# A change to a kernel

A Trainium2 kernel in raw Bass. Each change is traced through the code before it is run; then its result is given, and at the end why.

## The inputs

From the reference program:

~~~python
D_MODEL = 1024
BATCH = 1
SEQ = 256
DEPTH = 1
CHUNK = 64
CONV_WIDTH = 1024
CONV_K = 3
SSM_WIDTH = 512
SSM_GROUP = 16
SSM_GROUPS = SSM_WIDTH // SSM_GROUP
SSM_STATE = 64
DT_MIN = 1e-3
DT_MAX = 1e-1
N_BRANCHES = 2
IN_COLS = 3 * CONV_WIDTH + SSM_WIDTH + N_BRANCHES * D_MODEL
N_EXPERT_GROUPS = 4
EXPERTS_PER_GROUP = 8
N_EXPERTS = N_EXPERT_GROUPS * EXPERTS_PER_GROUP
EXPERT_FF = 512
TOP_K_INNER = 2
EPS = 1e-6
kernel_name = "hybrid_conv_s5_hiermoe_block"
_drawn_inputs = setup_inputs
def setup_inputs(seed: int = 0) -> dict:
    key = jax.random.key(seed)
    ks = jax.random.split(key, 24)
    f32 = jnp.float32
    nrm = lambda k, shape, scale: jax.random.normal(k, shape, f32) * scale
    L_, D = DEPTH, D_MODEL
    G, N, H = SSM_GROUPS, SSM_STATE, SSM_GROUP
    return {
        "x": nrm(ks[0], (BATCH, SEQ, D), 1.0),
        "norm_mix": 1.0 + nrm(ks[1], (L_, D), 0.01),
        "w_in": nrm(ks[2], (L_, D, IN_COLS), D ** -0.5),
        "conv_w": nrm(ks[3], (L_, CONV_K, 1, CONV_WIDTH), CONV_K ** -0.5),
        "conv_b": nrm(ks[4], (L_, CONV_WIDTH), 0.01),
        "w_conv_out": nrm(ks[5], (L_, CONV_WIDTH, D), CONV_WIDTH ** -0.5),
        "ssm_a_re": -0.5 + nrm(ks[6], (L_, G, N), 0.01),
        "ssm_a_im": jnp.pi * jnp.arange(N, dtype=f32)[None, None, :] + nrm(ks[7], (L_, G, N), 0.01),
        "ssm_log_dt": jax.random.uniform(ks[8], (L_, G), f32, math.log(DT_MIN), math.log(DT_MAX)),
        "ssm_b_re": nrm(ks[9], (L_, G, N, H), (2 * H) ** -0.5),
        "ssm_b_im": nrm(ks[10], (L_, G, N, H), (2 * H) ** -0.5),
        "ssm_c_re": nrm(ks[11], (L_, G, H, N), (2 * N) ** -0.5),
        "ssm_c_im": nrm(ks[12], (L_, G, H, N), (2 * N) ** -0.5),
        "ssm_d": nrm(ks[13], (L_, SSM_WIDTH), 1.0),
        "w_glu_a": nrm(ks[14], (L_, SSM_WIDTH, D), SSM_WIDTH ** -0.5),
        "w_glu_b": nrm(ks[15], (L_, SSM_WIDTH, D), SSM_WIDTH ** -0.5),
        "gate_bias": nrm(ks[16], (L_, N_BRANCHES, D), 0.01),
        "w_o": nrm(ks[17], (L_, D, D), D ** -0.5),
        "norm_ffn": 1.0 + nrm(ks[18], (L_, D), 0.01),
        "w_route_group": nrm(ks[19], (L_, D, N_EXPERT_GROUPS), D ** -0.5),
        "b_route_group": nrm(ks[20], (L_, N_EXPERT_GROUPS), 0.01),
        "w_route_expert": nrm(ks[21], (L_, D, N_EXPERTS), D ** -0.5),
        "b_route_expert": nrm(ks[22], (L_, N_EXPERTS), 0.01),
        "w_gate": nrm(jax.random.fold_in(ks[23], 0), (L_, N_EXPERTS, D, EXPERT_FF), D ** -0.5),
        "w_up": nrm(jax.random.fold_in(ks[23], 1), (L_, N_EXPERTS, D, EXPERT_FF), D ** -0.5),
        "w_down": nrm(jax.random.fold_in(ks[23], 2), (L_, N_EXPERTS, EXPERT_FF, D), EXPERT_FF ** -0.5),
        "norm_final": 1.0 + nrm(jax.random.fold_in(ks[23], 3), (D,), 0.01),
    }
def setup_inputs(seed=0):
    import zlib
    import numpy as np
    out = dict(_drawn_inputs(seed))
    spreads = {}
    factors = {'conv_b': 3.541,
     'ssm_a_re': 64.0,
     'ssm_log_dt': 16.452,
     'ssm_b_re': 25.32,
     'ssm_b_im': 17.075,
     'ssm_c_im': 12.059,
     'gate_bias': 8.0,
     'norm_ffn': 2.712,
     'b_route_group': 3.612,
     'b_route_expert': 8.0,
     'norm_final': 34.49,
     'ssm_a_im': 4.196,
     'ssm_c_re': 8.0}
    for name, (base, spread) in spreads.items():
        noise = np.random.default_rng([zlib.crc32(name.encode()), seed]).standard_normal(out[name].shape)
        drawn = base * np.exp(spread * noise) if base else spread * noise
        out[name] = __import__('jax').numpy.asarray(drawn.astype(out[name].dtype))
    for name, factor in factors.items():
        out[name] = (out[name] * factor).astype(out[name].dtype)
    return out
~~~

## The kernel

This version passes the check below. Parts that the changes do not touch are left out, as marked.

~~~python
from contextlib import ExitStack
import concourse.bass as bass
from concourse import mybir
D = 1024
T = 256
P = 128
KD = D // P
TB = T // P
SSM = 512
YB = SSM // P
GROUPS, STATE, GH = 32, 64, 16
ST = GROUPS * STATE // P
# ... lines 13 to 16 left out
UNIT = 4096
# ... lines 18 to 27 left out
def expert_units_in_order():
    units = [(0, "pair", w) for w in range(8)] + [(0, "rows", c) for c in range(KF)]
    for pk in range(1, PACKS):
        units += [(pk, what, e) for what in ("gate", "up") for e in range(PACK)]
# ... lines 32 to 35 left out
UNITS = expert_units_in_order()
UNSELECTED = 1.0e4
TWO_PI = 6.283185307179586
PI_HI, PI_MID = 6.28125, 0.0019350051879882812
PI_LO = TWO_PI - PI_HI - PI_MID
ROUNDER = 12582912.0
PI_CLAMP = 3.1415925
EULER = 2.718281828459045
MASKED = -1.0e30
# ... lines 45 to 51 stand in the diff
    for j in range(KD):
        mains += [("x", j), ("b", j)]
        mains += [("ga", j - GATE_LAG)] if j >= GATE_LAG else []
        mains += [("c", j)]
        mains += [("gb", j - GATE_LAG)] if j >= GATE_LAG else []
# ... lines 57 to 70 stand in the diff
    i32 = mybir.dt.int32
    bf16 = mybir.dt.bfloat16
    ALU = mybir.AluOpType
    ACT = mybir.ActivationFunctionType
    AX = mybir.AxisListType
    SCHEDULE = mixer_schedule()
    ctx = ExitStack()
    with ctx:
        def sb(name, shape, dt=f32):
# ... lines 80 to 86 left out
        s5c = sb("s5c", [P, 16, ST])
        dt_t = sb("dt_t", [P, ST])
        eul = sb("eul", [P, ST])
        par_i = sb("par_i", [P, 1], i32)
        par = sb("par", [P, 2])
        ptmp = sb("ptmp", [P, 2, ST, 8])
# ... lines 93 to 105 left out
        def region(name, n):
            flat = sb(name, [P, n])
            def view(at, *shape):
                size = 1
                for d in shape:
                    size *= d
                assert at + size <= n
                names = "abcd"[:len(shape)]
                form = f"p ({' '.join(names)}) -> p {' '.join(names)}"
                return flat[:, at:at + size].rearrange(form, **dict(zip(names, shape)))
            return view
        x_region = region("x_region", UNIT)
# ... lines 118 to 125 stand in the diff
        square_sum = ring[:, MIX_RING, KD * T:KD * T + 2 * T]
        diag = ring[:, MIX_RING, KD * T + 2 * T:KD * T + 3 * T].rearrange("p (b t) -> p b t", b=TB)
        rstd_row = ring[:, MIX_RING, KD * T + 3 * T:KD * T + 4 * T]
# ... lines 129 to 135 stand in the diff
        x_raw = m_region(0, KD, T)
        mixed = m_region(0, KD, T)
        y_sb = m_region(0, D)
        actT = m_region(D, KF, P)
        z_region = region("z_region", KD * T)
        bld = z_region(0, 2, ST, GH)
        btmp = z_region(512, 4, ST, GH)
        cld = z_region(1536, 2, YB, STATE)
        z_sb = z_region(0, KD, T)
# ... lines 145 to 149 left out
        uT = u_region(0, YB, T)
        g_ffn = u_region(0, D)
        y_region = region("y_region", D)
        yT = y_region(0, YB, T)
        g_fin = y_region(0, D)
        conv_region = region("conv_region", 8 * T + 8)
        xs = conv_region(0, 2, T)
        v_sb = conv_region(2 * T, 2, T + 2)
        ct = conv_region(4 * T + 4, 2, T)
# ... lines 159 to 169 left out
        BT = s5_region(0, YB, 2, P)
        CT = s5_region(1024, 2, YB, P)
        sprod = s5_region(2048, 2, 2, T)
        lowT = s5_region(3072, 2, ST, 16)
        highT = s5_region(3584, 2, ST, 16)
# ... lines 175 to 178 left out
        bank = [ctx.enter_context(nc.psum_tensor(f"bank{i}", [P, 512], f32)) for i in range(8)]
# ... lines 180 to 210 left out
        u_ready = sem("u_ready")
# ... lines 212 to 218 left out
        bt_ready = sem("bt_ready")
        ct_ready = sem("ct_ready")
        rot_ready = sem("rot_ready")
        bu_psum = sem("bu_psum")
        bu_used = sem("bu_used")
        q_ready = sem("q_ready")
        s_ready = sem("s_ready")
        q_used = sem("q_used")
        ypre_ready = sem("ypre_ready")
        y_ready = sem("y_ready")
        xbc_psum = sem("xbc_psum")
        xs_ready = sem("xs_ready")
        z_ready = sem("z_ready")
        ya_psum = sem("ya_psum")
        ya_ready = sem("ya_ready")
# ... lines 234 to 236 left out
        gb_ready = sem("gb_ready")
# ... lines 238 to 288 left out
        slots += list(zip((extra0, extra1, extra2), extra_in))
        def slot_of(v):
            return SLOT_ORDER[v % len(SLOT_ORDER)]
        def units_before(pk, what=None):
            return sum(p < pk or (p == pk and what is not None and w in what) for p, w, _ in UNITS)
# ... lines 294 to 299 left out
        def mix_loaded(eng, u):
            eng.wait_ge(loaded[u % MIX_RING], 16 * transfers_to(u % MIX_RING, range(u + 1)))
        def w8(u):
            return mix_slot(u).rearrange("p (k n) -> p k n", k=KD)
        def w4(u):
            return mix_slot(u).rearrange("p (k n) -> p k n", k=4)
        U_U, U_PARTS, U_CO, U_GLU, U_WO = 0, {"x": 1, "b": 2, "c": 3, "ga": 4, "gb": 5}, 11, (13, 15), (14, 16)
        def glu_half(u):
# ... lines 308 to 317 stand in the diff
                    x_sb[:, b, half].rearrange("p (q k) -> p q k", k=KD),
                    g_ffn[:, half].rearrange("p (q k) -> p q k", k=KD))
        GATHER_PARTS, GATHER_BANKS = ((0, 1), (2, 3, 4), (5, 6, 7)), (4, 6, 7)
        def gathered(part):
# ... lines 322 to 327 stand in the diff
            sp.dma_start(cols[:], columns[:]).then_inc(cols_in, 16)
            def first_piece(c):
                sp.dma_start(w8(U_U)[:, 2 * c:2 * c + 2, :].rearrange("p k n -> p (k n)"),
                             mix[U_U, :, 1024 * c:1024 * c + 1024]).then_inc(u_in[c], 16)
            for c in range(U_PIECES):
                sp.dma_start(x_raw[:, 2 * c:2 * c + 2, :].rearrange("p k t -> p (k t)"), x_columns[c]).then_inc(x_cols_in[c], 16)
                if c == 0:
                    first_piece(0)
            for c in range(1, U_PIECES):
                first_piece(c)
            for u in range(1, MIX_UNITS):
                if u == 1:
                    sp.dma_start(bld.rearrange("p i t h -> p (i t h)"), s5_b[:]).then_inc(b_in, 16)
                    sp.dma_start(cld.rearrange("p i b n -> p (i b n)"), s5_c[:]).then_inc(c_in, 16)
                if u == 5:
                    sp.dma_start(wr.rearrange("p k n -> p (k n)"), route_w[:]).then_inc(route_in, 16)
                    sp.dma_start(br[:], route_b[:]).then_inc(route_in, 16)
                if u >= MIX_RING:
                    sp.wait_ge(units_used, u - MIX_RING + 1)
                sp.dma_start(mix_slot(u), mix[u]).then_inc(loaded[u % MIX_RING], 16)
# ... lines 348 to 350 left out
            def expert_source(pk, what, part):
                if what == "pair":
                    return first[part]
                if what == "rows":
                    return first[8 + part] if pk == 0 else last_rows[part]
                if what == "half":
                    return last_halves[part]
                view = {"gate": gate_v, "up": up_v, "down": down_v}[what]
                return view[:, pk * PACK + part, :]
            def load_expert_unit(v):
                dst, landed = slots[slot_of(v)]
                src = expert_source(*UNITS[v])
                if v >= len(SLOT_ORDER):
                    sp.wait_ge(expert_units, v - len(SLOT_ORDER) + 1)
                elif slot_of(v) == RING + 2:
                    sp.wait_ge(residual_psum, 1)
                    sp.wait_ge(h2_ready, TB)
                elif slot_of(v) == MIX_RING:
                    sp.wait_ge(mixed_ready, KD)
                elif slot_of(v) < RING:
                    sp.wait_ge(units_used, last_mix_unit(slot_of(v)) + 1)
                sp.dma_start(dst[:, 0:src.shape[1]], src).then_inc(landed, 16)
            def over_load():
                with sp.Fori(1, ROUNDS) as rnd:
                    with sp.If(most_r > rnd * SLOTS):
                        with sp.Fori(0, PACKS) as it:
                            base = ((rnd - 1) * PACKS + it + 1) * PACK_UNITS
                            sp.wait_ge(over_units, base)
                            for w in range(PACK_UNITS):
                                e = w % PACK
                                view, landed = ((gate_v, over_gate), (up_v, over_up), (down_v, over_down))[w // PACK]
                                if w == 2 * PACK:
                                    sp.wait_ge(over_units, base + PACK)
                                sp.dma_start(slots[w % (2 * PACK)][0].rearrange("p (e n) -> p e n", e=1),
                                             view[:, bass.ds(it * PACK + e, 1), :]).then_inc(landed, 16)
            sp.wait_ge(s_ready, ST)
            sp.wait_ge(q_used, ST)
# ... lines 388 to 390 left out
            sp.wait_ge(most_ready, 1)
            most_r = sp.value_load(most[0:1, 0:1], min_val=0, max_val=T)
            with sp.If(most_r > SLOTS):
                sp.wait_ge(expert_units, before_last)
                over_load()
                sp.wait_ge(over_done, 1)
            for v in range(before_last, len(UNITS)):
                load_expert_unit(v)
            for b in range(TB):
                sp.wait_ge(out_dve, b + 1)
                sp.wait_ge(out_act, b + 1)
                sp.dma_start(out[0, b * P:(b + 1) * P, :], o_sb[:, b, :]).then_inc(stored, 16)
            sp.wait_ge(stored, 16 * TB)
        @block.gpsimd
        def _(pool):
            steps = [0]
            def link(ins):
                steps[0] += 1
                ins.then_inc(pool_step, 1)
                pool.wait_ge(pool_step, steps[0])
# ... lines 411 to 418 left out
            nc.gpsimd.tensor_tensor(dt_t[:], eul[:], cols[:, R_LOGDT:R_LOGDT + ST], ALU.pow).then_inc(dt_ready, 1)
            nc.gpsimd.memset(ones16[:], 1.0)
            nc.gpsimd.memset(zb, 0.0)
            nc.gpsimd.memset(v_sb, 0.0)
# ... lines 423 to 427 left out
            pool.wait_ge(expo_ready, 1)
            nc.gpsimd.tensor_tensor(s5c[:, 2, :], eul[:], s5c[:, 1, :], ALU.pow).then_inc(rho_ready, 1)
            pool.wait_ge(meansq, 1)
            nc.gpsimd.tensor_tensor(stat[:, 4:6], stat[:, 2:4], halfneg[:], ALU.pow).then_inc(rstd, 1)
            nc.gpsimd.affine_select(out=upper16[:], in_=ones[:], compare_op=ALU.is_gt, fill=0.0, base=0,
                                    pattern=[[1, P]], channel_multiplier=-1)
            nc.gpsimd.iota(from_end[:], pattern=[[-1, NE]], base=NE, channel_multiplier=0,
                           allow_small_or_imprecise_dtypes=True)
# ... lines 436 to 442 stand in the diff
            for t in range(ST):
                state_sums(t)
            def route_weights():
                pool.wait_ge(exp_ready, 2)
                link(nc.gpsimd.tensor_scalar(rs[:, 10, :], rs[:, 9, :], 1.0, None, ALU.add))
                pool.wait_ge(group_sum, 1)
                link(nc.gpsimd.tensor_tensor(rs[:, 12, :], rs[:, 10, :], rs[:, 11, :], ALU.mult))
                link(nc.gpsimd.tensor_tensor(rs[:, 13, :], rs[:, 12, :], minus_one[:], ALU.pow))
# ... lines 451 to 454 left out
                nc.gpsimd.tensor_tensor(weight, rt[:, :, 9, :], rt[:, :, 10, :], ALU.add).then_inc(weight_ready, 1)
# ... lines 456 to 466 left out
        def _(act):
            steps = [0]
            def link(ins):
                steps[0] += 1
                ins.then_inc(act_step, 1)
                act.wait_ge(act_step, steps[0])
            act.wait_ge(cols_in, 16)
            for k in range(KD):
                if k % 2 == 0:
                    act.wait_ge(x_cols_in[k // 2], 16)
                nc.scalar.activation(h_raw[:, k, :], x_raw[:, k, :], ACT.Copy,
# ... lines 478 to 481 left out
            act.wait_ge(row_psum, 1)
            nc.scalar.activation(rstd_row, bank[0][:, 0:T], ACT.Copy).then_inc(row_ready, 1)
            act.wait_ge(bt_psum, 1)
            for i in range(2):
                ins = nc.scalar.activation(BT[:, :, i, :], bank[4 + i][:].rearrange("p (b n) -> p b n", b=YB), ACT.Copy)
            ins.then_inc(bt_ready, 1)
            def main(what, n):
                if what == "x":
# ... lines 490 to 496 stand in the diff
                                         bias=cols[:, R_GATEB + n:R_GATEB + n + 1]).then_inc(ga_ready, 1)
                elif what == "gb":
# ... lines 499 to 515 stand in the diff
            act.dma_start(g_ffn, norm_ffn.to_broadcast([P, D])).then_inc(ffn_in, 16)
            for n in range(KD):
                act.wait_ge(glu_psum, 2 * n + 1)
                if n >= 2:
                    act.wait_ge(mixed_ready, n - 1)
                nc.scalar.activation(gate[:, n % 2, :], bank[2 * (n % 2)][:, 0:T], ACT.Sigmoid).then_inc(glu_sig, 1)
            act.wait_ge(glu_psum, 2 * KD)
            act.dma_start(g_fin, norm_final.unsqueeze(0).to_broadcast([P, D])).then_inc(fin_in, 16)
            for b in range(TB):
# ... lines 525 to 528 left out
            for k in EVEN_BANKS:
                act.wait_ge(h2T_psum, k - k % 2 + 2)
                nc.scalar.activation(hT[:, k, :], psum_half(8 + k), ACT.Copy).then_inc(hT_act, 1)
            act.wait_ge(h2T_psum, KD)
            act.wait_ge(rstd, 2)
            for b in range(TB):
                nc.scalar.activation(h2[:, b], h2[:, b], ACT.Copy, scale=stat[:, 4 + b:5 + b]).then_inc(h2_ready, 1)
# ... lines 536 to 542 left out
            def expert_pack(o, done, gate_used):
                for part in range(2):
                    if part == 1:
                        act.wait_ge(wselT_psum[o], done)
                        nc.scalar.activation(wselT, bank[5][:, 0:TB * P].rearrange("p (b t) -> p b t", b=TB),
                                             ACT.Copy).then_inc(wselT_ready[o], 1)
                    act.wait_ge(gather_psum[o], done * 3 - 2 + part)
                    nc.scalar.activation(*gathered(part), ACT.Copy).then_inc(xT_act[o], 1)
# ... lines 551 to 553 left out
                nc.scalar.activation(actT, bank[4][:].rearrange("p (c s) -> p c s", c=KF),
                                     ACT.Copy).then_inc(actT_ready[o], 1)
                act.wait_ge(down_psum[o], done * 2 - 1)
                nc.scalar.activation(y_sb[:, 0:512], bank[6][:], ACT.Copy).then_inc(y_act[o], 1)
# ... lines 558 to 584 left out
            for b in range(TB):
                act.wait_ge(rstd, 3 + b)
                nc.scalar.activation(o_sb[:, b, 0:512], o_sb[:, b, 0:512], ACT.Copy, scale=stat[:, 4 + b:5 + b]).then_inc(out_act, 1)
        @block.vector
        def _(dve):
            steps = [0]
            def link(ins):
                steps[0] += 1
                ins.then_inc(dve_step, 1)
                dve.wait_ge(dve_step, steps[0])
            V = nc.vector
            def mean_square():
                V.tensor_scalar(stat[:, 2:4], stat[:, 0:2], 1.0 / D, EPS, ALU.mult, ALU.add).then_inc(meansq, 1)
            def left_mean(b):
                V.tensor_scalar(stat[:, b:b + 1], stat[:, 6 + 2 * b:7 + 2 * b], 1.0 / D, EPS, ALU.mult, ALU.add).then_inc(left_ready, 1)
            def row_mean(b):
                V.tensor_scalar(stat[:, 2 + b:3 + b], stat[:, 7 + 2 * b:8 + 2 * b], 1.0 / D, stat[:, b:b + 1],
                                ALU.mult, ALU.add).then_inc(meansq, 1)
            for piece in range(U_PIECES):
# ... lines 604 to 606 left out
                if piece >= 1:
                    dve.wait_ge(square_step, 2 * piece)
                    V.tensor_tensor(square_sum, squares[:, 0] if piece == 1 else square_sum, squares[:, piece], ALU.add)\
# ... lines 610 to 612 left out
            are, aim = cols[:, R_ARE:R_ARE + ST], cols[:, R_AIM:R_AIM + ST]
# ... lines 614 to 617 left out
            link(V.tensor_scalar(c(7), c(3), 1.0 / TWO_PI, ROUNDER, ALU.mult, ALU.add))
            link(V.tensor_scalar(c(7), c(7), ROUNDER, None, ALU.subtract))
            for part in (PI_HI, PI_MID, PI_LO):
                link(V.scalar_tensor_tensor(c(3), c(7), -part, c(3), ALU.mult, ALU.add))
            V.tensor_scalar(c(4), c(3), PI_CLAMP, -PI_CLAMP, ALU.min, ALU.max).then_inc(angle_ready, 1)
            dve.wait_ge(square_psum, 1)
            V.tensor_scalar(stat[:, 2:4], bank[1][:, 0:TB], 1.0 / D, EPS, ALU.mult, ALU.add).then_inc(meansq, 1)
# ... lines 625 to 627 left out
            link(V.tensor_scalar(par[:, 0:1], par[:, 1:2], -1.0, 1.0, ALU.mult, ALU.add))
# ... lines 629 to 639 left out
            link(V.tensor_tensor(c(8), c(8), c(9), ALU.add))
# ... lines 641 to 643 left out
            link(V.tensor_scalar(c(6), c(6), -2.0, 1.0, ALU.mult, ALU.add))
# ... lines 645 to 650 left out
            link(V.tensor_tensor(c(12), c(12), c(13), ALU.add))
# ... lines 652 to 662 left out
            kr = c(14).unsqueeze(2).to_broadcast([P, ST, GH])
            ki = c(15).unsqueeze(2).to_broadcast([P, ST, GH])
# ... lines 665 to 668 left out
            for g in range(2):
                h = slice(64 * g, 64 * g + 64)
                V.tensor_tensor(zb[h, 0, :, GH * g:GH * g + GH], btmp[h, 0], btmp[h, 1], ALU.subtract)
                ins = V.tensor_tensor(zb[h, 1, :, GH * g:GH * g + GH], btmp[h, 2], btmp[h, 3], ALU.add)
            ins.then_inc(zb_ready, 1)
            for n in range(YB):
                dve.wait_ge(u_psum, n + 1)
                V.tensor_tensor(uT[:, n, :], bank[U_BANKS[n]][:, 0:T], rstd_row, ALU.mult).then_inc(u_ready, 1)
            def conv(j):
                s = j % 2
# ... lines 679 to 690 stand in the diff
            for tbl, first in ((lowT, None), (highT, lowT)):
                if first is None:
                    V.tensor_copy(power(0, 1, tbl), c(6).unsqueeze(2))
                    link(V.tensor_copy(power(1, 1, tbl), c(5).unsqueeze(2)))
                else:
                    conv(0)
                    r8, i8 = power(0, 8, first), power(1, 8, first)
                    V.tensor_tensor(ptmp[:, 0, :, 0:1], r8, r8, ALU.mult)
                    V.tensor_tensor(ptmp[:, 1, :, 0:1], i8, i8, ALU.mult)
# ... lines 700 to 702 left out
                while n < 16:
                    if n > 1:
# ... lines 705 to 711 left out
                        pr = power(0, n, tbl).to_broadcast([P, ST, m])
                        pi = power(1, n, tbl).to_broadcast([P, ST, m])
# ... lines 714 to 719 left out
                        link(V.tensor_tensor(tbl[:, 1, :, n + 1:2 * n], t0, t1, ALU.add))
                    n *= 2
            def rotations(b):
# ... lines 723 to 725 left out
                tmp = rtmp.rearrange("p t (h l) -> p t h l", l=16)
# ... lines 727 to 731 left out
                V.tensor_tensor(o[1], o[1], tmp, ALU.add).then_inc(rot_ready, 1)
                dve.wait_ge(rot_ready, b + 1)
            dve.wait_ge(dve_step, steps[0])
            dve.wait_ge(bt_psum, 2)
            for i, (src, scale) in enumerate(((6, 1.0), (7, -1.0))):
                ins = V.tensor_scalar(CT[:, i], bank[src][:].rearrange("p (b n) -> p b n", b=YB), scale, None, ALU.mult)
            ins.then_inc(ct_ready, 1)
            rotations(0)
            def s5_step(t):
                b, q = t // 4, t % 4
                cos, sin = rot[:, b % 2, 0, q, :], rot[:, b % 2, 1, q, :]
# ... lines 743 to 749 stand in the diff
                dve.wait_ge(bu_used, t + 1)
                zin, zst = turned[:, 0], turned[:, 1]
                V.tensor_tensor(zin[:, 0, :], turned[:, 0, 0, :], turned[:, 1, 1, :], ALU.add)
                link(V.tensor_tensor(zin[:, 1, :], turned[:, 0, 1, :], turned[:, 1, 0, :], ALU.subtract))
                rho = s5c[:, 2, t:t + 1].to_broadcast([P, T])
                V.tensor_tensor_scan(zst[:, 0, :], rho, zin[:, 0, :], 0.0, ALU.mult, ALU.add)
# ... lines 756 to 787 stand in the diff
                dve.wait_ge(glu_sig, n + 1)
                dve.wait_ge(glu_psum, 2 * n + 2)
                link(V.tensor_tensor(xs[:, 0, :], bank[2 * (n % 2) + 1][:, 0:T], gate[:, n % 2, :], ALU.mult))
                link(V.tensor_tensor(xs[:, 1, :], xs[:, 0, :], gate_b[:, n, :], ALU.mult))
                V.tensor_tensor(mixed[:, n, :], mixed[:, n, :], xs[:, 1, :], ALU.add).then_inc(mixed_ready, 1)
                dve.wait_ge(mixed_ready, n + 1)
            dve.wait_ge(ffn_in, 16)
            for b in range(TB):
                dve.wait_ge(x_in_s[b], 16)
                for h in range(2):
                    xs_h = x_sb[:, b, 512 * h:512 * h + 512]
                    dve.wait_ge(wo_psum, 2 * b + h + 1)
                    V.tensor_tensor(xs_h, bank[4 + 2 * b + h][:], xs_h, ALU.add).then_inc(x2_ready, 1)
# ... lines 801 to 825 left out
            for b in range(TB):
                r = stat[:, 4 + b:5 + b]
                ins = V.scalar_tensor_tensor(lg[:, b, :], logits[:, b, :], r, br[:], ALU.mult, ALU.add)
# ... lines 829 to 835 left out
            for b in range(TB):
                ins = V.tensor_tensor(rt[:, b, 6, :].rearrange("p (g e) -> p g e", g=NEG),
                                      lg[:, b, NEG:].rearrange("p (g e) -> p g e", g=NEG),
                                      rt[:, b, 4, 0:NEG].unsqueeze(2).to_broadcast([P, NEG, EG]), ALU.add)
# ... lines 840 to 842 left out
            link(V.scalar_tensor_tensor(rcol(6), rcol(7), 3.0 * MASKED, rcol(6), ALU.mult, ALU.add))
# ... lines 844 to 846 left out
            V.tensor_tensor(member[:], rcol(7), rcol(8), ALU.add).then_inc(member_ready, 1)
            dve.wait_ge(exp_ready, 1)
            V.tensor_reduce(rs[:, 11, :], rcol(1, NEG), AX.X, ALU.add).then_inc(group_sum, 1)
            dve.wait_ge(member_ready, 1)
            link(V.tensor_scalar(rcol(11), member[:], -UNSELECTED, UNSELECTED, ALU.mult, ALU.add))
            dve.wait_ge(rank_psum, 1)
            V.tensor_tensor(rank, rcol(11), bank[5][:, 0:2 * NE].rearrange("p (b n) -> p b n", b=TB), ALU.add).then_inc(rank_ready, 1)
# ... lines 854 to 870 left out
            def main_pack(pk):
                experts = slice(pk * PACK, (pk + 1) * PACK)
# ... lines 873 to 877 left out
            def over_experts():
                V.tensor_scalar(over_no, slot_no[:], float(SLOTS), None, ALU.add).then_inc(over_slots, 1)
                with dve.Fori(1, ROUNDS) as rnd:
                    with dve.If(most_r > rnd * SLOTS):
# ... lines 882 to 885 left out
                        V.tensor_scalar(over_no, over_no, float(SLOTS), None, ALU.add).then_inc(over_slots, 1)
# ... lines 887 to 894 left out
            def times_gain(b, h):
                half = slice(512 * h, 512 * h + 512)
# ... lines 897 to 914 left out
        def _(pe):
            pe.sem_inc(over_units, PACK_UNITS)
            MM = nc.tensor.matmul
            def keep_clock(to, n):
                for _ in range(n):
                    MM(bank[to][:, 0:P], ident[:], ident[:], start=True, stop=True)
# ... lines 921 to 923 left out
            def project(dst, w, n, rhs, done, kn=KD, arrives=None):
                for k in range(kn):
                    if arrives is not None:
                        pe.wait_ge(arrives, k + 1)
                    ins = MM(dst, w[:, k, n * P:(n + 1) * P], rhs[:, k, :], start=k == 0, stop=k == kn - 1)
                    if k == 0 and owed[0]:
                        ins.then_inc(units_used, owed[0])
                        owed[0] = 0
                return ins.then_inc(done, 1)
            for k in range(KD):
# ... lines 934 to 936 left out
                for n in range(YB):
                    ins = MM(bank[U_BANKS[n]][:, 0:T], w8(U_U)[:, k, n * P:(n + 1) * P], h_raw[:, k, :],
# ... lines 939 to 941 left out
                if k == 2:
                    pe.wait_ge(square_step, 2 * U_PIECES - 1)
                    for b in range(TB):
                        for i in range(2):
                            ins = MM(bank[1][:, b:b + 1], square_sum[:, i * T + b * P:i * T + b * P + P], ones[:, 0:1],
                                     start=i == 0, stop=i == 1)
                    ins.then_inc(square_psum, 1)
                if k == 4:
                    pe.wait_ge(diag_ready, 1)
                    for b in range(TB):
                        ins = MM(bank[0][:, b * P:(b + 1) * P], ones[:], diag[:, b, :], start=True, stop=True)
                    ins.then_inc(row_psum, 1)
            owed[0] += 1
            def state_matrices():
                pe.wait_ge(zb_ready, 1)
                for i in range(2):
                    for b in range(YB):
# ... lines 959 to 962 left out
                pe.wait_ge(u_ready, YB)
                for i in range(2):
                    for b in range(YB):
                        ins = nc.tensor.transpose(bank[6 + i][:, b * P:(b + 1) * P],
                                                  zc[:, i, b].rearrange("p g n -> p (g n)"), ident[:])
                ins.then_inc(bt_psum, 1)
            def main(what, n):
                if what == "co":
                    if n == 0:
# ... lines 972 to 1045 stand in the diff
                pe.wait_ge(mixed_ready, k + 1)
                mix_loaded(pe, U_WO[k // 4])
                for b in range(TB):
                    for h in range(2):
                        ins = MM(bank[4 + 2 * b + h][:], mixed[:, k, b * P:(b + 1) * P],
                                 w4(U_WO[k // 4])[:, k % 4, 512 * h:512 * h + 512], start=k == 0, stop=k == KD - 1)
                        if k == KD - 1:
                            ins.then_inc(wo_psum, 1)
# ... lines 1054 to 1060 stand in the diff
                for i in range(2):
                    project(bank[2 * (n % 2) + i][:, 0:T], glu_half(U_GLU[n // 4])[:, i], n % 4, yT, glu_psum, YB)
                if n == 3:
                    owed[0] += 1
                if n == KD - 1:
                    pe.wait_ge(glu_psum, 2 * KD)
                    pe.sem_inc(units_used, 1)
                if n >= 1:
                    project_out(n - 1)
# ... lines 1070 to 1084 left out
            for k in range(KD):
# ... lines 1086 to 1089 left out
                ins = MM(bank[4][0:N_LOGITS, 0:T], wr[:, k, :], hT[:, k, :], start=k == 0, stop=k == KD - 1)
            ins.then_inc(lgT_psum, 1)
            for b in range(TB):
                for h in range(2):
                    ins = MM(bank[2 * b + h][:], ident[:], x_sb[:, b, 512 * h:512 * h + 512], start=True, stop=True)
# ... lines 1095 to 1103 left out
            MM(bank[5][:, 0:NE], upper16[:], member[:, 0, :], start=True, stop=True)
            MM(bank[5][:, NE:2 * NE], ones16[:], member[:, 0, :], start=True, stop=False)
            MM(bank[5][:, NE:2 * NE], upper16[:], member[:, 1, :], start=False, stop=True)
            MM(bank[5][:, 2 * NE:3 * NE], ones16[:], member[:, 0, :], start=True, stop=False)
            MM(bank[5][:, 2 * NE:3 * NE], ones16[:], member[:, 1, :], start=False, stop=True).then_inc(rank_psum, 1)
# ... lines 1109 to 1116 left out
            def quarter(e):
                return slice(SLOTS * e, SLOTS * e + SLOTS)
            def gather(o, ks):
                for k in ks:
                    part = GATHER_PARTS.index(next(p for p in GATHER_PARTS if k in p))
                    at = (k - GATHER_PARTS[part][0]) * P
                    for b in range(TB):
                        ins = MM(bank[GATHER_BANKS[part]][:, at:at + P], h2[:, b, k, :],
# ... lines 1125 to 1142 left out
            def combine(o, done):
                for h in range(2):
                    pe.wait_ge((y_act, y_dve)[h][o], done)
                    for b in range(TB):
                        MM(bank[2 * b + h][:], wselT[:, b, :], y_sb[:, 512 * h:512 * h + 512],
                           start=False, stop=True, skip_group_check=True)
            def whole_gate_up(o, done, to, of_expert):
                for k in range(KD):
                    for e in range(PACK):
                        ins = MM(bank[to][quarter(e), :], xT[:, k, quarter(e)], of_expert[e][:, FF * k:FF * k + FF],
                                 start=k == 0, stop=k == KD - 1)
                ins.then_inc(up_psum[o], 1)
            def whole_down(o, done, of_expert):
                for h in range(2):
                    for c in range(KF):
                        for e in range(PACK):
                            ins = MM(bank[6 + h][quarter(e), :], actT[:, c, quarter(e)],
# ... lines 1160 to 1179 left out
            def first_pack():
                tokens_in(0, 1)
                pe.wait_ge(xT_act[0], 1)
                for w in range(8):
# ... lines 1184 to 1190 left out
                    for kk in range(2):
                        k = 2 * (w // 2) + kk
                        for e in range(PACK):
                            ins = MM(bank[4 + w % 2][quarter(e), :], xT[:, k, quarter(e)], wt[:, e, FF * kk:FF * kk + FF],
# ... lines 1195 to 1210 left out
            def down_rows(o, c, wt):
                for h in range(2):
                    for e in range(PACK):
                        ins = MM(bank[6 + h][quarter(e), :], actT[:, c, quarter(e)], wt[:, e, 512 * h:512 * h + 512],
# ... lines 1215 to 1219 left out
            def combine_part(h, b):
                ins = MM(bank[2 * b + h][:], wselT[:, b, :], y_sb[:, 512 * h:512 * h + 512],
                         start=False, stop=True, skip_group_check=True)
                ins.then_inc(moe_psum, 1)
            def last_down():
# ... lines 1225 to 1227 left out
                for h in range(2):
                    wt = expert_view(expert_loaded(first + KF - 1 + h), 512)
                    for e in range(PACK):
                        ins = MM(bank[6 + h][quarter(e), :], actT[:, KF - 1, quarter(e)], wt[:, e, :], start=False, stop=True)
# ... lines 1232 to 1266 left out
def laid_out(inputs):
# ... lines 1268 to 1271 left out
    log_dt = np.repeat(one["ssm_log_dt"].reshape(ST, 2).T, STATE, axis=0)
# ... lines 1273 to 1279 left out
    def glu(h):
        return np.concatenate([in_tiles(one[w][:, 512 * h:512 * h + 512], YB, 512) for w in ("w_glu_b", "w_glu_a")], axis=1)
# ... lines 1282 to 1286 left out
    s5_b = np.stack([one[b].reshape(ST, P, GH).transpose(1, 0, 2) for b in ("ssm_b_re", "ssm_b_im")], axis=1)
    s5_c = np.stack([one[c].reshape(YB, P, STATE).transpose(1, 0, 2) for c in ("ssm_c_re", "ssm_c_im")], axis=1)
# ... lines 1289 to 1304 left out
def kernel(**inputs):
# ... lines 1306 to 1310 left out
    for name, laid in laid_out(inputs).items():
        a = np.ascontiguousarray(laid)
        arrays[f"in_{name}"] = a
        args.append(nc.dram_tensor(f"in_{name}", a.shape, mybir.dt.from_np(a.dtype), kind="ExternalInput").ap())
    args.append(nc.dram_tensor("out_dram", (1, T, D), mybir.dt.float32, kind="ExternalOutput").ap())
# ... lines 1316 to 1318 left out
~~~

## The check

Each version is built for the chip and then run in the instruction-level simulator with its race detector on. The run must end, and the outputs must be finite and agree with the reference within bounds. A version can fail by a data race, a semaphore race, a deadlock, NaN or inf, wrong values, a read of memory that it has not written, or a refusal by the build. The simulator fills memory that was never written with NaN and refuses most reads of bytes that still belong to an earlier tile. The race detector takes semaphore waits and drains, with what follows from them, as order. Queue order serves between TensorE's matmuls and transposes, except in the row-tile case below; on another engine it does not order a compute instruction's write after an earlier compute instruction's read, whatever the distance. It also counts as data races, when nothing orders them, two engines on one PSUM bank and 32-partition quadrant, reads included; two matmuls from different row tiles of one tiling mode into one bank and quadrant; and two Pool instructions in which different Q7 cores both read or both write the same 16 partitions, the cores being counted from each operand's start partition. A wait on an engine's compute instruction covers its earlier compute instructions. Most reads of SBUF or PSUM bytes last written under another tensor's name are refused, padding included.

## Change 1, to the kernel above

~~~diff
--- before.py
+++ after.py
@@ -45,7 +45,7 @@
 R_GMIX, R_ARE, R_AIM, R_LOGDT, R_CONVW, R_CONVB, R_GATEB, R_SSMD, N_COLS = 0, 8, 24, 40, 56, 80, 88, 104, 108
 EVEN_BANKS, ODD_BANKS = (0, 1, 4, 5), (2, 3, 6, 7)
 N_LOGITS = NEG + NE
-S5_LAG = 2
+STATES_KEPT = 6
 GATE_LAG = 2
 def mixer_schedule():
     mains = []
@@ -57,14 +57,17 @@
     for n in range(KD - GATE_LAG, KD):
         mains += [("ga", n), ("gb", n)]
     mains += [("co", n) for n in range(KD)]
-    order, step = [], 0
+    behind = {7 + t * 9 // 4: ("step", t) for t in range(ST)}
+    products = dict(zip((22, 31, 40), (("ypre", b) for b in range(YB - 1))))
+    array = dict(zip((7, 15, 25, 34), (("bu", b) for b in range(YB))))
+    states = dict(zip((20, 26, 35, 45), (("out", b) for b in range(YB))))
+    order = []
     for g, main in enumerate(mains):
         order.append(main)
-        while step < ST + S5_LAG and g == 7 + step * 9 // 4:
-            order.append(("s5", step))
-            step += 1
-    assert step == ST + S5_LAG
-    return order
+        order += [table[g] for table in (array, states, behind, products) if g in table]
+        if g == 42:
+            order += [("gelu", b) for b in range(YB - 1)]
+    return order + [("ypre", YB - 1), ("gelu", YB - 1)]
 def block_kernel(nc, x_in, x_columns, columns, mix, s5_b, s5_c, norm_ffn, route_w, route_b, first, last_rows, last_halves,
                  w_gate, w_up, w_down, norm_final, out):
     f32 = mybir.dt.float32
@@ -118,8 +121,9 @@
         hT = x_region(TB * D, KD, T)
         x_sb = x_region(0, TB, D)
         h_raw = x_region(0, KD, T)
-        rtmp = x_region(0, 4, T)
+        rtmp = x_region(4 * T, 4, T)
         turned = x_region(4 * T, 2, 2, T)
+        s_more = x_region(0, 2, 2, T)
         extra2 = x_region(0, UNIT)
         gate_b = ring[:, MIX_RING, 0:KD * T].rearrange("p (k t) -> p k t", k=KD)
         squares = ring[:, MIX_RING, 0:KD * T].rearrange("p (c n) -> p c n", c=U_PIECES)
@@ -129,7 +133,7 @@
         h2_region = region("h2_region", TB * D)
         zb = h2_region(0, 2, ST, 2 * GH)
         zc = h2_region(D, 2, YB, 2, STATE)
-        s_sb = h2_region(0, 4, 2, T)
+        s_first = h2_region(0, 4, 2, T)
         h2 = h2_region(0, TB, KD, P)
         o_sb = h2_region(0, TB, D)
         m_region = region("m_region", KD * T)
@@ -308,10 +312,13 @@
             return mix_slot(u).rearrange("p (i k n) -> p i k n", i=2, k=4)
         def psum_half(i):
             return bank[i // 2][:, (i % 2) * T:(i % 2) * T + T]
+        ACT_BANK, Y_BANK, CO_BANKS = 0, 3, (0, 2, 1)
+        def conv_bank(j):
+            return 1 + j % 2
         def gate_bank(what, n):
-            if n + GATE_LAG < KD:
-                return 2 * (n % 2)
-            return 0 if what == "ga" else 2
+            return conv_bank(KD - 2) if what == "gb" and n + GATE_LAG >= KD else ACT_BANK
+        def co_bank(n):
+            return CO_BANKS[n % len(CO_BANKS)]
         def scaled_half(b, h):
             half = slice(512 * h, 512 * h + 512)
             return (h2[:, b, :, 64 * h:64 * h + 64].rearrange("p k q -> p q k"),
@@ -322,6 +329,9 @@
             ks = GATHER_PARTS[part]
             return (xT[:, ks[0]:ks[-1] + 1, :],
                     bank[GATHER_BANKS[part]][:, 0:len(ks) * P].rearrange("p (k s) -> p k s", k=len(ks)))
+        def state(t):
+            t %= STATES_KEPT
+            return s_first[:, t] if t < 4 else s_more[:, t - 4]
         block = ctx.enter_context(nc.Block())
         @block.sync
         def _(sp):
@@ -436,7 +446,7 @@
             nc.gpsimd.iota(slot_no[:], pattern=[[1, SLOTS]], base=0, channel_multiplier=0,
                            allow_small_or_imprecise_dtypes=True).then_inc(slots_moved, 1)
             def state_sums(t):
-                s, sp = s_sb[:, t % 4], sprod[:, t % 2]
+                s, sp = state(t), sprod[:, t % 2]
                 pool.wait_ge(q_ready, t + 1)
                 nc.gpsimd.tensor_tensor(s[:, 0, :], s[:, 0, :], sp[:, 1, :], ALU.subtract)
                 nc.gpsimd.tensor_tensor(s[:, 1, :], s[:, 1, :], sp[:, 0, :], ALU.add).then_inc(s_ready, 1)
@@ -490,7 +500,7 @@
                     act.wait_ge(xbc_psum, 3 * n + 1)
                     if n >= 2:
                         act.wait_ge(z_ready, n - 1)
-                    nc.scalar.activation(xs[:, n % 2, :], bank[2 * (n % 2)][:, 0:T], ACT.Copy).then_inc(xs_ready, 1)
+                    nc.scalar.activation(xs[:, n % 2, :], bank[ACT_BANK][:, 0:T], ACT.Copy).then_inc(xs_ready, 1)
                 elif what == "ga":
                     act.wait_ge(ga_psum, n + 1)
                     nc.scalar.activation(mixed[:, n, :], bank[gate_bank("ga", n)][:, 0:T], ACT.Sigmoid,
@@ -499,17 +509,13 @@
                     act.wait_ge(gb_psum, n + 1)
                     nc.scalar.activation(gate_b[:, n, :], bank[gate_bank("gb", n)][:, 0:T], ACT.Sigmoid,
                                          bias=cols[:, R_GATEB + KD + n:R_GATEB + KD + n + 1]).then_inc(gb_ready, 1)
-            def s5(t):
-                if t >= 6 and (t - 6) % 4 == 0:
-                    gelu((t - 6) // 4)
-                if t == ST + S5_LAG - 1:
-                    gelu(YB - 1)
             def gelu(b):
                 act.wait_ge(ypre_ready, b + 1)
                 nc.scalar.activation(yT[:, b, :], yT[:, b, :], ACT.Gelu_apprx_tanh).then_inc(y_ready, 1)
             for what, n in SCHEDULE:
-                s5(n) if what == "s5" else main(what, n)
+                gelu(n) if what == "gelu" else main(what, n)
             act.wait_ge(s_ready, ST)
+            act.wait_ge(q_used, 12)
             act.wait_ge(rot_ready, YB)
             for b in range(TB):
                 act.dma_start(x_sb[:, b, :], x_in[0, b * P:(b + 1) * P, :]).then_inc(x_in_s[b], 16)
@@ -679,12 +685,12 @@
                 w = [cols[:, R_CONVW + KD * i + j:R_CONVW + KD * i + j + 1] for i in range(3)]
                 dve.wait_ge(xs_ready, j + 1)
                 dve.wait_ge(xbc_psum, 3 * j + 3)
-                link(V.tensor_tensor(v_sb[:, s, 2:T + 2], bank[2 * s + 1][:, T:2 * T], xs[:, s, :], ALU.mult))
+                link(V.tensor_tensor(v_sb[:, s, 2:T + 2], bank[conv_bank(j)][:, T:2 * T], xs[:, s, :], ALU.mult))
                 link(V.tensor_scalar(ct[:, 0, :], v_sb[:, s, 2:T + 2], w[2], cols[:, R_CONVB + j:R_CONVB + j + 1],
                                      ALU.mult, ALU.add))
                 link(V.scalar_tensor_tensor(ct[:, 1, :], v_sb[:, s, 1:T + 1], w[1], ct[:, 0, :], ALU.mult, ALU.add))
                 link(V.scalar_tensor_tensor(ct[:, 0, :], v_sb[:, s, 0:T], w[0], ct[:, 1, :], ALU.mult, ALU.add))
-                V.tensor_tensor(z_sb[:, j, :], bank[2 * s + 1][:, 0:T], ct[:, 0, :], ALU.mult).then_inc(z_ready, 1)
+                V.tensor_tensor(z_sb[:, j, :], bank[conv_bank(j)][:, 0:T], ct[:, 0, :], ALU.mult).then_inc(z_ready, 1)
                 dve.wait_ge(z_ready, j + 1)
             def power(i, k, tbl):
                 return tbl[:, i, :, k:k + 1]
@@ -743,7 +749,7 @@
                 if q == 0 and b:
                     rotations(b)
                 dve.wait_ge(bu_psum, t + 1)
-                bu = bank[4 + t % 2][:].rearrange("p (i t) -> p i t", i=2)
+                bu = bank[4 + t % 4][:].rearrange("p (i t) -> p i t", i=2)
                 cos2, sin2 = (w.unsqueeze(1).to_broadcast([P, 2, T]) for w in (cos, sin))
                 V.tensor_tensor(turned[:, 0], bu, cos2, ALU.mult)
                 V.tensor_tensor(turned[:, 1], bu, sin2, ALU.mult).then_inc(bu_used, 1)
@@ -756,32 +762,30 @@
                 link(V.tensor_tensor_scan(zst[:, 1, :], rho, zin[:, 1, :], 0.0, ALU.mult, ALU.add))
                 if t >= 2:
                     dve.wait_ge(s_ready, t - 1)
-                if t >= 4:
-                    dve.wait_ge(q_used, t - t % 2 - 2)
-                V.tensor_tensor(s_sb[:, t % 4], zst, cos2, ALU.mult)
+                if t >= STATES_KEPT:
+                    dve.wait_ge(q_used, 4 * ((t - STATES_KEPT) // 4) + 4)
+                V.tensor_tensor(state(t), zst, cos2, ALU.mult)
                 ins = V.tensor_tensor(sprod[:, t % 2], zst, sin2, ALU.mult)
                 ins.then_inc(q_ready, 1)
                 dve.wait_ge(q_ready, t + 1)
             def y_pre(b):
                 dve.wait_ge(q_used, 4 * b + 4)
                 V.scalar_tensor_tensor(yT[:, b, :], uT[:, b, :], cols[:, R_SSMD + b:R_SSMD + b + 1],
-                                       bank[6 + b % 2][:, 0:T], ALU.mult, ALU.add).then_inc(ypre_ready, 1)
+                                       bank[Y_BANK][:, 0:T], ALU.mult, ALU.add).then_inc(ypre_ready, 1)
             def main(what, n):
                 if what == "c" and n > 0:
                     conv(n)
                 elif what == "co":
                     dve.wait_ge(ya_psum, n + 1)
                     dve.wait_ge(ga_ready, n + 1)
-                    V.tensor_tensor(mixed[:, n, :], bank[n % 4][:, 0:T], mixed[:, n, :], ALU.mult).then_inc(ya_ready, 1)
-            def s5(t):
-                if t < ST:
-                    s5_step(t)
-                if t >= 6 and (t - 6) % 4 == 0:
-                    y_pre((t - 6) // 4)
-                if t == ST + S5_LAG - 1:
-                    y_pre(YB - 1)
+                    V.tensor_tensor(mixed[:, n, :], bank[co_bank(n)][:, 0:T], mixed[:, n, :], ALU.mult).then_inc(ya_ready, 1)
             for what, n in SCHEDULE:
-                s5(n) if what == "s5" else main(what, n)
+                if what == "step":
+                    s5_step(n)
+                elif what == "ypre":
+                    y_pre(n)
+                else:
+                    main(what, n)
             dve.wait_ge(gb_ready, KD)
             dve.wait_ge(ya_ready, KD)
             for n in range(KD):
@@ -972,74 +976,76 @@
                         pe.wait_ge(ga_ready, KD)
                     if n == 2:
                         pe.wait_ge(gb_ready, KD)
-                    if n >= 4:
-                        pe.wait_ge(ya_ready, n - 3)
+                    if n >= 3:
+                        pe.wait_ge(ya_ready, n - 2)
                     mix_loaded(pe, U_CO + n // 4)
-                    project(bank[n % 4][:, 0:T], w8(U_CO + n // 4), n % 4, z_sb, ya_psum, arrives=z_ready if n == 0 else None)
+                    project(bank[co_bank(n)][:, 0:T], w8(U_CO + n // 4), n % 4, z_sb, ya_psum, arrives=z_ready if n == 0 else None)
                     if n % 4 == 3:
                         owed[0] += 1
                     return
                 unit = U_PARTS[what] + 5 * (n // 4)
-                s = 2 * (n % 2)
                 if what == "x":
+                    if 1 <= n <= GATE_LAG:
+                        pe.wait_ge(xs_ready, n)
+                    elif n > GATE_LAG:
+                        pe.wait_ge(gb_ready, n - GATE_LAG)
+                    dst, done = bank[ACT_BANK][:, 0:T], xbc_psum
+                elif what == "b":
                     if n >= 2:
                         pe.wait_ge(z_ready, n - 1)
-                    if n >= 2 + GATE_LAG:
-                        pe.wait_ge(gb_ready, n - 1 - GATE_LAG)
-                    dst, done = bank[s][:, 0:T], xbc_psum
-                elif what == "b":
-                    dst, done = bank[s + 1][:, 0:T], xbc_psum
+                    dst, done = bank[conv_bank(n)][:, 0:T], xbc_psum
                 elif what == "c":
-                    dst, done = bank[s + 1][:, T:2 * T], xbc_psum
+                    dst, done = bank[conv_bank(n)][:, T:2 * T], xbc_psum
                 elif what == "ga":
                     if n + GATE_LAG < KD:
                         pe.wait_ge(xs_ready, n + GATE_LAG + 1)
+                    elif n + GATE_LAG == KD:
+                        pe.wait_ge(gb_ready, n)
                     else:
-                        pe.wait_ge(gb_ready, KD - GATE_LAG - 1)
                         pe.wait_ge(ga_ready, n)
                     dst, done = bank[gate_bank(what, n)][:, 0:T], ga_psum
                 else:
                     if n + GATE_LAG < KD:
                         pe.wait_ge(ga_ready, n + 1)
+                    elif n + GATE_LAG == KD:
+                        pe.wait_ge(z_ready, KD - 1)
                     else:
                         pe.wait_ge(gb_ready, n)
                     dst, done = bank[gate_bank(what, n)][:, 0:T], gb_psum
-                if (what, n) == ("x", 1):
-                    pe.wait_ge(u_ready, YB)
                 mix_loaded(pe, unit)
                 project(dst, w8(unit), n % 4, hT, done, arrives=hT_ready if (what, n) == ("x", 0) else None)
                 if n % 4 == 3:
                     owed[0] += 1
-            def s5(t):
-                if t < ST and t % 2 == 0:
-                    b, q = t // 4, t % 4
-                    if t == 0:
-                        pe.wait_ge(bt_ready, 1)
-                        pe.wait_ge(u_ready, YB)
-                    if t >= 2:
-                        pe.wait_ge(bu_used, t)
-                    for i in range(2):
-                        for n in range(2):
-                            r = slice(32 * (q + n), 32 * (q + n) + 32)
-                            ins = MM(bank[4 + n][:, i * T:(i + 1) * T], BT[r, b, i, :], uT[r, b, :],
-                                     start=True, stop=True)
-                    ins.then_inc(bu_psum, 2)
-                if t > S5_LAG and t % 2:
-                    t -= S5_LAG + 1
-                    b, q = t // 4, t % 4
-                    if t == 0:
-                        pe.wait_ge(ct_ready, 1)
-                    if q == 0 and b >= 2:
-                        pe.wait_ge(ypre_ready, b - 1)
-                    pe.wait_ge(s_ready, t + 2)
-                    for i in range(2):
-                        for n in range(2):
-                            c = slice(32 * (q + n), 32 * (q + n) + 32)
-                            ins = MM(bank[6 + b % 2][c, 0:T], CT[:, i, b, c], s_sb[:, (t + n) % 4, i, :],
-                                     start=i == 0, stop=i == 1)
-                    ins.then_inc(q_used, 2)
+            def row_tile(q):
+                return slice(32 * q, 32 * q + 32)
+            def scan_in(b):
+                if b == 0:
+                    pe.wait_ge(bt_ready, 1)
+                    pe.wait_ge(ct_ready, 1)
+                    pe.wait_ge(u_ready, YB)
+                else:
+                    pe.wait_ge(bu_used, 4 * b)
+                for i in range(2):
+                    for q in range(4):
+                        ins = MM(bank[4 + q][:, i * T:(i + 1) * T], BT[row_tile(q), b, i, :], uT[row_tile(q), b, :],
+                                 start=True, stop=True)
+                ins.then_inc(bu_psum, 4)
+            def scan_out(b):
+                if b >= 1:
+                    pe.wait_ge(ypre_ready, b)
+                pe.wait_ge(s_ready, 4 * b + 4)
+                for i in range(2):
+                    for q in range(4):
+                        ins = MM(bank[Y_BANK][row_tile(q), 0:T], CT[:, i, b, row_tile(q)], state(4 * b + q)[:, i, :],
+                                 start=i == 0, stop=i == 1)
+                ins.then_inc(q_used, 4)
             for what, n in SCHEDULE:
-                s5(n) if what == "s5" else main(what, n)
+                if what == "bu":
+                    scan_in(n)
+                elif what == "out":
+                    scan_out(n)
+                elif what not in ("step", "ypre", "gelu"):
+                    main(what, n)
                 if (what, n) == ("c", 0):
                     state_matrices()
             def project_out(k):
@@ -1054,7 +1060,7 @@
             pe.wait_ge(y_ready, YB)
             for n in range(KD):
                 if n < 2:
-                    pe.wait_ge(ya_ready, 6 + 2 * n)
+                    pe.wait_ge(ya_ready, 7 + n)
                 if n >= 2:
                     pe.wait_ge(mixed_ready, n - 1)
                 mix_loaded(pe, U_GLU[n // 4])
~~~

### Trace

1. The hunks in order:
   - `STATES_KEPT = 6` replaces `S5_LAG`.
   - `mixer_schedule` now places "bu", "out", "step", "ypre" and "gelu" items separately.
   - `rtmp` moves to x_region 1024..2047. `s_more` takes x_region 0..1023. `s_sb` becomes `s_first`.
   - The helpers `conv_bank`, `co_bank`, `Y_BANK` and `state` are added, and `gate_bank` is rewritten.
   - Pool's `state_sums` uses `state(t)`.
   - ACT reads x from bank 0, its gelus move, and it gains `wait_ge(q_used, 12)`.
   - DVE changes its conv, bu, y and co banks, and the `q_used` wait.
   - PE has new waits for x, b, ga, gb and co, loses the `u_ready` wait at x1, and issues scan products four at a time.
   - The GLU waits on `ya_ready` become 7+n.

2. The schedule by hand. The mains are x0 b0 c0 (0–2), x1 b1 c1 (3–5), then five per j: x2 6, b2 7, ga0 8, c2 9, gb0 10, up to x7 31, b7 32, ga5 33, c7 34, gb5 35. Then ga6 36, gb6 37, ga7 38, gb7 39, co0..co7 40..47.
   - Steps 0..15 fall at 7, 9, 11, 13, 16, 18, 20, 22, 25, 27, 29, 31, 34, 36, 38, 40.
   - bu is at 7, 15, 25, 34. out is at 20, 26, 35, 45. ypre is at 22, 31, 40 and the end. Gelus 0–2 are at 42, gelu 3 at the end.
   - Every g used lies in 0..47, so no item is lost.

3. Can PE and DVE wait on each other in the scan?
   - bu1 at 15 needs `bu_used` 4 (step 3, at 13). bu2 at 25 needs 8 (step 7, at 22). bu3 at 34 needs 12 (step 11, at 31).
   - out0 at 20 needs `s_ready` 4 (step 3). out1 at 26 needs 8 (step 7) and `ypre_ready` 1 (at 22). out2 at 35 needs 12 (step 11) and ypre 2 (at 31). out3 at 45 needs 16 (step 15, at 40) and ypre 3 (at 40, after step 15).
   - DVE in return: step 6 at 20 needs out0 at 20, and out0 depends on step 3 only. Step 10 at 29 needs out1. Step 14 at 38 needs out2. ypre 3 needs out3, which has only co work around it.
   - Each dependency points to an earlier place, so there is no cycle.

4. Is a state slot overwritten too early? The wait is `4 * ((t - STATES_KEPT) // 4) + 4`.
   - t=6..9 waits for 4 and replaces states 0..3, all of block 0.
   - t=10..13 waits for 8 and replaces 4..7.
   - t=14,15 waits for 12 and replaces 8,9.
   - `q_used` rises by 4 on the last matmul of a block. The Trainium skill (TensorE page) states that matmuls complete in program order, so the whole block's reads are covered. Pool's old sums are covered too, through PE's `s_ready, 4 * b + 4`.

5. Bank 0 runs x0, x1, x2, ga0, gb0, x3, ga1, gb1, …
   - x1 waits `xs_ready` 1 and x2 waits 2. ga0 waits `xs_ready` 3, gb0 `ga_ready` 1, x3 `gb_ready` 1. A middle trip: x5 waits `gb_ready` 3, the read of gb2.
   - At the end: x7 waits `gb_ready` 5, ga5 `xs_ready` 8, gb5 `ga_ready` 6, ga6 `gb_ready` 6, ga7 `ga_ready` 7. co0 waits `ga_ready` 8.
   - Each write follows the ACT read of the previous tenant.

6. Banks 1 and 2 hold b and c.
   - b_n waits `z_ready` n-1, so conv n-2 has finished with that bank.
   - gb6 goes to conv_bank(6) = 1 and waits `z_ready` 7, the end of conv 6. gb7 waits `gb_ready` 7.
   - co1 uses bank 2, where conv 7 read. co0's `arrives=z_ready` already waited to 8 for k=7.
   - co2 uses bank 1 after `gb_ready` 8.
   - co3..co7 reuse the bank of co n-3 and wait `ya_ready` n-2, exactly that read.
   - GLU n=0 writes banks 0 and 1, last held by co6 and co5: `ya_ready` 7 covers both. n=1 writes 2 and 3, held by co7 and the scan: 8, and `y_ready` 4, cover them.

7. Was the removed `u_ready` wait at x1 needed for the U banks? `state_matrices()` runs after c0 and before x1, and contains `pe.wait_ge(u_ready, YB)`. The values of `U_BANKS` are left out, but all its reads precede x1, b1 and out0. x0, b0 and c0 keep their former banks 0, 1, 1. Redundant wait.

8. Banks 4–7 for scan input held the transposes. scan_in(0) waits `bt_ready` (ACT read 4,5) and `ct_ready` (DVE read 6,7).
   - Row tile q writes only bank 4+q, both halves, so different row tiles never share a bank here. This answers the PSUM page's warning on row tiles.
   - DVE reads `bank[4 + t % 4]`, matching t=4b+q, after `bu_psum` t+1; the jump by 4 only makes it later.
   - The w_o products later enter banks 4–7 after `mixed_ready`, which DVE raises past step 15.

9. Bank 3 receives four column tiles, quadrant q each, with i=0 starting and i=1 accumulating. Does the start of quadrant 1 wipe quadrant 0? By the Trainium skill's PSUM page the cleared region is bank by written quadrant, so the groups are independent. The next block waits `ypre_ready` b, so DVE never reads while PE writes.

10. `rtmp` now shares 1024..2047 with `turned`; does DVE order these on itself? A step ends with `dve.wait_ge(q_ready, t + 1)` after the last read of `zst`. rotations ends with `dve.wait_ge(rot_ready, b + 1)` after the last read of `tmp`. Both directions carry a wait, and both are views of one flat tensor.

11. First tenants: these bytes were h_raw. conv(0) waited `xbc_psum` 3, which follows `hT_ready` up to 8 and all of PE's h_raw reads. The maker of hT is left out, yet its count is a prerequisite. rotations(0) comes after conv(0), and state(4) at place 16 later still. `state(t)` is fully written by DVE before Pool updates it.

12. x_sb then overwrites 0..2047. s_more holds t = 4, 5, 10, 11; the last two are in block 2, so `q_used` 12 suffices. `s_ready` 16 covers Pool and, through `q_ready` 16, `turned`. States 12..15 sit in slots 0..3, which is s_first in h2_region, outside x_sb. ACT's g_ffn load over uT follows gelu 3, hence ypre 3, the last uT read; PE's scan reads are earlier.

13. ACT: gelus 0–2 wait `ypre_ready` up to 3, met by DVE at 40 through out2. ga and gb are finished by 39 on ACT, so the gelus hold nothing PE needs before `y_ready`. At the start ACT waits `bt_psum` 1, which PE raises before x1's `xs_ready` wait. ACT's `main` takes the other item names and matches none.

14. Weighing: banks, state slots and schedule all close. The riskiest new access is DVE writing `state(6)` over state 0, closed by `dve.wait_ge(q_used, …)` with value 4; next is x_sb over s_more, closed by `act.wait_ge(q_used, 12)`. Shapes and engine operands are as before, with no memory added. The forecast is a pass, the residual risk being lines left out that might still use an old name.

Verdict before the run: it passes the check (chance of passing: 90 in 100).

### Result

The version passed the check. It also gave the right result on a Trainium2 chip.

## Why change 1 passed

A near version deadlocked:

~~~text
DeadlockException: Deadlock detected!
simulate(): machine quiescent with 55 timeline(s) still parked — deadlock:
  core 0 I-1213: parked on SemWait { wait: SyncWait { sync_type: semaphore, id: 158, ant_name: Some("bu_psum"), wait_mode: sem_ge_imm, wait_value: Some(9), wait_reg: None }, receive_overhead_ns: 7 }
  core 0 I-2056: parked on SemWait { wait: SyncWait { sync_type: semaphore, id: 159, ant_name: Some("bu_used"), wait_mode: sem_ge_imm, wait_value: Some(8), wait_reg: None }, receive_overhead_ns: 29 }
[cut]
~~~

From that version to this one:

~~~diff
--- before.py
+++ after.py
@@ -59,5 +59,5 @@
     mains += [("co", n) for n in range(KD)]
     behind = {7 + t * 9 // 4: ("step", t) for t in range(ST)}
-    behind.update(zip((22, 31, 40), (("ypre", b) for b in range(YB - 1))))
+    products = dict(zip((22, 31, 40), (("ypre", b) for b in range(YB - 1))))
     array = dict(zip((7, 15, 25, 34), (("bu", b) for b in range(YB))))
     states = dict(zip((20, 26, 35, 45), (("out", b) for b in range(YB))))
@@ -65,6 +65,6 @@
     for g, main in enumerate(mains):
         order.append(main)
-        order += [table[g] for table in (array, states, behind) if g in table]
-        if g == 41:
+        order += [table[g] for table in (array, states, behind, products) if g in table]
+        if g == 42:
             order += [("gelu", b) for b in range(YB - 1)]
     return order + [("ypre", YB - 1), ("gelu", YB - 1)]
~~~

It holds because every scan step keeps its own place in the schedule. Steps sit at `7 + t * 9 // 4`, which puts steps 7, 11 and 15 at 22, 31 and 40. Those are also the keys of the first three "ypre" items. The passing version keeps the latter in a separate `products` dict and reads `(array, states, behind, products)`, so both are emitted, the step first.

The near version put them into the same dict with `behind.update(...)`. Equal keys overwrote ("step", 7), ("step", 11) and ("step", 15). DVE then ran steps 0 to 6 and went on to step 8, which waits `bu_psum` for t + 1 = 9. PE raises `bu_psum` to 8 with two scan inputs; its third, `scan_in(2)`, first waits `bu_used` for 4 * 2 = 8. With step 7 gone, only 7 increments exist. The message prints exactly these two waits, 9 and 8. That each belongs to DVE and PE follows from the code, since the message names no engine.

The rule comes from the code: `scan_in(b)` needs all 4b earlier steps. The gelus' move from 41 to 42 plays no part in these two waits. The simulator and the chip run both passed for this version; the near version on a chip is not run.

The trace in hindsight. Step 3 decided it: it found the providing item earlier for each wait, including `bu_used` 8 from "step 7, at 22" and ypre "at 40, after step 15". Step 2 is false in its reason: "Every g used lies in 0..47, so no item is lost". Range does not suffice: the near version's places also lay in 0..47 and three steps were lost. What saves them is that 22, 31 and 40 occur in two different dicts. The trace listed the shared places but never named this collision as the risk.

Step 7 left `U_BANKS` unseen and step 11 the writer of hT; the simulator pass settles both doubts for the checker, and the correct chip result agrees with it.

To carry over. When a schedule is built from dicts keyed by place, list the keys of every item kind that goes into one dict and look for equal ones: an `update` silently drops the earlier item, and a counted semaphore wait may then never be met.
